# A change to a kernel

A Trainium2 kernel in Tile. Each change is traced through the code before it is run; then its result is given, and at the end why.

## The inputs

From the reference program:

~~~python
D_MODEL = 1024
BATCH = 1
SEQ = 1024
DEPTH = 2
N_MIXERS = 2
N_MLSTM_LAYERS = (DEPTH + 1) // 2
N_CONV_LAYERS = DEPTH // 2
MLSTM_INNER = 2 * D_MODEL
MLSTM_HEADS = 4
MLSTM_HEAD_DIM = MLSTM_INNER // MLSTM_HEADS
QKV_BLOCK = 4
MLSTM_CONV = 4
CHUNK = 64
CONF_KERNEL = 31
D_FF = 2816
FFN_CONV = 3
EPS = 1e-6
kernel_name = "hybrid_mlstm_conformer_convffn_adaln"
_first_inputs = setup_inputs
_narrow_inputs = setup_inputs
~~~

The reference program's inputs, by name, type and shape:

~~~text
x: float32 [1, 1024, 1024]
c: float32 [1, 1024]
ada_w: float32 [2, 1024, 6144]
ada_b: float32 [2, 6144]
norm_mix_g: float32 [2, 1024]
norm_ffn_g: float32 [2, 1024]
final_g: float32 [1024]
mlstm_w_up: float32 [1, 1024, 4096]
mlstm_conv_w: float32 [1, 4, 2048]
mlstm_conv_b: float32 [1, 2048]
mlstm_wq: float32 [1, 512, 4, 4]
mlstm_wk: float32 [1, 512, 4, 4]
mlstm_wv: float32 [1, 512, 4, 4]
mlstm_w_if: float32 [1, 6144, 8]
mlstm_b_if: float32 [1, 8]
mlstm_ln_w: float32 [1, 2048]
mlstm_skip: float32 [1, 2048]
mlstm_w_down: float32 [1, 2048, 1024]
conf_w_pw1: float32 [1, 1024, 2048]
conf_b_pw1: float32 [1, 2048]
conf_dw_w: float32 [1, 31, 1024]
conf_dw_b: float32 [1, 1024]
conf_ln_g: float32 [1, 1024]
conf_ln_b: float32 [1, 1024]
conf_w_pw2: float32 [1, 1024, 1024]
conf_b_pw2: float32 [1, 1024]
ffn_w_up: float32 [2, 1024, 5632]
ffn_conv_w: float32 [2, 3, 5632]
ffn_conv_b: float32 [2, 5632]
ffn_w_down: float32 [2, 2816, 1024]
~~~

## The kernel

This version passes the check below. Parts that the changes do not touch are left out, as marked.

~~~python
from contextlib import ExitStack
from itertools import chain
import concourse.bass as bass
import concourse.tile as tile
from concourse import mybir
from concourse._compat import with_exitstack
F32 = mybir.dt.float32
F32R = mybir.dt.float32r
AF = mybir.ActivationFunctionType
ALU = mybir.AluOpType
PSUM = bass.MemoryType.PSUM
DRAM = bass.MemoryType.DRAM
P = 128
D = 1024
S = 1024
DEPTH = 2
KB = D // P
HS = 512
NHALF = S // HS
INNER = 2048
IB = INNER // P
HEADS = 4
CB = IB // HEADS
DH = INNER // HEADS
NJ = S // P
FF = 2816
FB = FF // P
MK = 4
CK = 31
FK = 3
# ... lines 31 to 72 left out
def trunk(ctx, tc, a):
    nc = tc.nc
    v, sc, gp, pe = nc.vector, nc.scalar, nc.gpsimd, nc.tensor
    dma = nc.sync.dma_start
    main = ctx.enter_context(tc.tile_pool(name="main", bufs=1))
    hpool = ctx.enter_context(tc.tile_pool(name="hpool", bufs=16))
    wpool = ctx.enter_context(tc.tile_pool(name="wpool", bufs=3))
    tpool = ctx.enter_context(tc.tile_pool(name="tpool", bufs=4))
    psum = ctx.enter_context(tc.tile_pool(name="psum", bufs=8, space=PSUM))
    dpool = ctx.enter_context(tc.tile_pool(name="dpool", bufs=1, space=DRAM))
    def phase(name, bufs=1, side=None):
        return tc.tile_pool(name=name, bufs=bufs, side=side, reuse_waits="tile")
    uid = [0]
    def nm(s):
        uid[0] += 1
        return f"{s}_{uid[0]}"
    def ps(shape=(P, HS)):
        return psum.tile(list(shape), F32, tag="ps", name=nm("ps"), padded_shape=[P, HS])
    def t512(dt=F32, tag="t512"):
        return tpool.tile([P, HS], dt, tag=tag, name=nm(tag))
# ... lines 93 to 96 left out
    def pv(name, *idx):
        o, w = PAR[name]
        i = 0
        dims = {
            "ada_b": (DEPTH, 48),
            "gmix": (DEPTH, KB),
            "gffn": (DEPTH, KB),
            "mcw": (MK, IB),
            "fcw": (DEPTH, FK, 2 * FB),
            "fcb": (DEPTH, 2 * FB),
            "dww": (CK, KB),
        }.get(name, (w,))
        for n, k in zip(dims, idx):
            i = i * n + k
        left = 1
        for n in dims[len(idx):]:
            left *= n
            i *= n
        return par[:, o + i : o + i + left]
    def cv(name):
        o, w = CON[name]
        return con[:, o : o + w]
    ones = main.tile([P, P], F32, name="ones")
    gp.memset(ones, 1.0)
# ... lines 121 to 127 stand in the diff
    def raw_tile():
        return wpool.tile([P, 1024], F32, tag="raw", name=nm("raw"))
    def ada_block(layer, b):
        crep, pool, bufs = ada_
        w = pool.tile([P, D], F32, tag="ada", name=nm("ada"), bufs=bufs)
        dma(w, a["ada"][layer, b])
        v.scalar_tensor_tensor(w, w, 1.0, crep, ALU.mult, ALU.mult, accum_out=mod[:, layer, b : b + 1])
        v.tensor_tensor(mod[:, layer, b : b + 1], mod[:, layer, b : b + 1], pv("ada_b", layer, b), ALU.add)
    def scale_of(layer, which, k0, k1):
        g = pv("gmix" if which == 0 else "gffn", layer)
        b = 24 * which + 8
        v.scalar_tensor_tensor(
            sclA[:, layer, which, k0:k1], mod[:, layer, b + k0 : b + k1], 1.0, g[:, k0:k1], ALU.add, ALU.mult
        )
    def ada_part(layer, part):
        for k in range(KB):
            ada_block(layer, 8 * part + k)
        if part in (1, 4):
            scale_of(layer, part // 3, 0, KB)
# ... lines 147 to 165 stand in the diff
            )
    def proj(w, acts):
        o = ps()
        for k in range(len(acts)):
            proj_k(o, w, acts, k, len(acts))
        return o
    def inverse_rms(total):
        r = t512()
        sc.activation(r, total, AF.Sqrt, scale=1.0 / D, bias=epst)
# ... lines 175 to 186 left out
    def htile():
        return hpool.tile([P, 2, HS], F32R, tag="h", name=nm("h"))
    class Norm:
        def __init__(self, x, layer, which):
            self.x, self.layer, self.which = x, layer, which
            self.acts = [[], []]
            self.r = [None, None]
        def affine(self, k):
            layer, which = self.layer, self.which
            b = 24 * which + k
            return sclA[:, layer, which, k : k + 1], mod[:, layer, b : b + 1]
        def stats(self, h):
            if self.r[h] is None:
                self.r[h] = rms_scale(self.x, h * HS)
        def apply(self, h, k):
            if k < len(self.acts[h]):
                return
            A, sh = self.affine(k)
            t = t512()
            v.scalar_tensor_tensor(t, self.x[:, k, h * HS : (h + 1) * HS], A, self.r[h], ALU.mult, ALU.mult)
            hl = htile()
            sc.activation(hl[:, 0], t, AF.Identity, bias=sh)
            v.scalar_tensor_tensor(hl[:, 1], t, sh, hl[:, 0].bitcast(F32), ALU.add, ALU.subtract)
            self.acts[h].append(hl)
        def prepare(self, h):
# ... lines 212 to 217 stand in the diff
            if h:
                for k in range(0, KB, 2):
                    dma(self.x[:, k : k + 2, sl], a["x"][:, k : k + 2, sl])
            o = ps()
            for k in range(KB):
                s = t512()
                sc.activation(s, self.x[:, k, sl], AF.Square)
                if not h:
                    pe.matmul(o, ones, s, start=k == 0, stop=k == KB - 1)
                elif k:
                    gp.tensor_tensor(acc, acc, s, ALU.add)
                else:
                    acc = s
            if h:
                pe.matmul(o, ones, acc, start=True, stop=True)
            self.r[h] = inverse_rms(o)
        def apply(self, h, k):
            if h == 0:
                ada_block(0, 8 + k)
                ada_block(0, k)
                scale_of(0, 0, k, k + 1)
            A, sh = self.affine(k)
            xs = self.x[:, k, h * HS : (h + 1) * HS]
            (v, gp)[h].tensor_tensor(xs, xs, self.r[h], ALU.mult)
            hl = htile()
            sc.activation(hl[:, 0], xs, AF.Identity, scale=A, bias=sh)
            sc.activation(xs, xs, AF.Identity, scale=A, bias=sh)
            (v, gp)[h].tensor_tensor(hl[:, 1], xs, hl[:, 0].bitcast(F32), ALU.subtract)
            self.acts[h].append(hl)
    class Ready:
        def __init__(self, make):
            self.acts = [[], []]
            self.make = make
        def stats(self, h):
            pass
        def apply(self, h, k):
            self.acts[h].append(self.make(h, k))
    class Weights:
        def __init__(self, srcs):
            self.srcs = list(srcs)
            self.tiles = []
        def load(self, n, **kw):
            while len(self.tiles) < min(n, len(self.srcs)):
                self.tiles.append(load_weight(self.srcs[len(self.tiles)], **kw))
        def get(self, i):
            self.load(i + 2)
            return self.tiles[i]
    SKEW = 3
    def up_stream(ws, src, n, lead=3, both=False):
        ws.load(lead)
        first = [ws.tiles[i] for i in range(lead)]
        os = [[ps() for _ in range(lead)] for h in range(NHALF)]
        def lead_step(h, k, who=range(lead)):
            for i in who:
                if 0 <= k < KB:
                    proj_k(os[h][i], first[i], src.acts[h], k, KB)
        src.stats(0)
        if both:
            for k in range(KB + SKEW):
                for h, q in ((0, k), (1, k - SKEW)):
                    if 0 <= q < KB:
                        src.apply(h, q)
                        lead_step(h, q)
                if k == 0:
                    src.stats(1)
        else:
            for k in range(KB + SKEW):
                if k < KB:
                    src.apply(0, k)
                lead_step(0, k, range(lead - 1))
                lead_step(0, k - SKEW, range(lead - 1, lead))
                if k == 2:
                    src.stats(1)
            for k in range(KB):
                src.apply(1, k)
                lead_step(1, k)
        order = [(i, h) for h in range(NHALF) for i in range(lead)]
        if both:
            order.sort()
            order += [(lead, h) for h in range(NHALF)]
            for h in range(NHALF):
                os[h].append(proj(ws.get(lead), src.acts[h]))
        for i, h in order:
            yield i, h, os[h][i]
        for i in range(lead + both, n):
            w = ws.get(i)
            for h in range(NHALF):
                yield i, h, proj(w, src.acts[h])
    def conv_tile(pool, nk):
        u = pool.tile([P, nk - 1 + S], F32, tag="u", name=nm("u"), bufs=3)
        gp.memset(u[:, : nk - 1], 0.0)
        return u
    def causal_conv(pool, u, o, h, taps, bias, nk, bufs):
        c0 = h * HS
        sc.copy(u[:, nk - 1 + c0 : nk - 1 + c0 + HS], o)
        c = pool.tile([P, HS], F32, tag="c", name=nm("c"), bufs=bufs)
        sc.activation(c, o, AF.Identity, scale=taps[nk - 1], bias=bias)
        for i in range(nk - 2, -1, -1):
            v.scalar_tensor_tensor(c, u[:, i + c0 : i + c0 + HS], taps[i], c, ALU.mult, ALU.add)
        return c
# ... lines 318 to 379 stand in the diff
        hn_d = [dpool.tile([P, S], F32, name=f"hn_d{j}") for j in range(IB)]
        v_d = [dpool.tile([NJ, P, DH], F32, name=f"v_d{h}") for h in range(HEADS)]
        rows_d = dpool.tile([2, HEADS, S], F32, name="rows_d")
        if True:
            m4 = keep.tile([P, 2, IB, 4], F32, name="m4")
            biases = keep.tile([P, HEADS, NJ, NJ], F32, name="biases")
            vmean = keep.tile([P, HEADS, NJ], F32, name="vmean")
            mask4 = cv("mask4")
            g2 = k1.tile([P, IB, 9], F32, name="g2")
            g1r = k1.tile([P, 2, IB, 8], F32R, name="g1r")
            gst = [k1.tile([P, P], F32R, name=f"gst{i}") for i in range(2)]
            for g in gst:
                gp.memset(g.bitcast(F32), 0.0)
            grow = k1.tile([16, S], F32, name="grow")
# ... lines 394 to 400 stand in the diff
            with phase("m0", 1) as mp:
                wxt = mp.tile([P, IB * 4 * 4 + 3 * IB * 8 * 4], F32, name="wxt")
                dma(wxt, a["wx"])
                wkx = wxt[:, : IB * 16].rearrange("p (j i o) -> p j i o", j=IB, i=4)
                wif = [
                    wxt[:, IB * 16 + n * IB * 32 : IB * 16 + (n + 1) * IB * 32].rearrange(
                        "p (j g o) -> p j g o", j=IB, g=8
# ... lines 408 to 410 left out
                wq = pv("wq").rearrange("p (j o) -> p j o", j=IB)
# ... lines 412 to 418 left out
                g1 = mp.tile([P, IB, 8], F32, name="g1", bufs=1)
# ... lines 420 to 434 left out
            with ExitStack() as es:
                mp = es.enter_context(phase("m1", 2))
                def post(j, u, xc, xr):
# ... lines 438 to 440 left out
                    for h in range(NHALF):
                        sl = slice(h * HS, (h + 1) * HS)
# ... lines 443 to 458 left out
                    hd, jj = divmod(j, CB)
# ... lines 460 to 501 left out
                def gates():
# ... lines 503 to 522 left out
                    R = HEADS * NJ
# ... lines 524 to 575 left out
                    kt = gpool.tile([1, HEADS, NJ * NJ], F32, name="kt", bufs=1)
                    v.memset(kt, 0.0)
                    for d in range(1, NJ):
# ... lines 579 to 581 left out
                        src = kt[:, :, d - 1 : d - 1 + step * (n - 1) + 1 : step]
# ... lines 583 to 592 left out
                    at = gpool.tile([P, R], F32, name="gat", bufs=1)
# ... lines 594 to 617 left out
            with phase("m2", 2) as mp:
                spilled = (hn_d, xc_d, sz_d)
                early = {}
                def tail(n):
                    early[n, 0] = gated(n, 0, spilled, htile())
                    early[n, 1] = gated(n, 1, spilled, htile())
# ... lines 624 to 626 left out
                stream = up_stream(Weights(a["mdown"][m] for m in range(KB)), Ready(ready), KB, 2)
                stream = chain([next(stream)], stream)
                finish()
        return stream, spilled
    def attention(mp, xc_d, v_d, hn_d, rows_d, m4, biases, vmean, tail):
# ... lines 632 to 634 left out
        def load_keys(hd):
            xr, ms = [], []
            for cc in range(CB):
# ... lines 638 to 647 left out
                r = raw_tile()
                dma(r, xc_d[j])
                ts = [htile() for _ in range(NHALF)]
                for h, t in enumerate(ts):
                    split(r[:, h * HS : (h + 1) * HS], t[:, 0], t[:, 1])
                xr.append(ts)
            heads[hd] = [xr, ms, None]
        def load_values(hd):
            vr = []
            for I2 in range(NJ // 2):
                r = raw_tile()
# ... lines 659 to 673 stand in the diff
            c0 = hf * HS
            mr = mp.tile([P, HS], F32, tag="mr", name=nm("mr"))
            dma(mr, rows_d[0, hd : hd + 1, c0 : c0 + HS].broadcast_to([P, HS]))
            grep = mp.tile([P, HS], F32, tag="grep", name=nm("grep"))
            dma(grep, rows_d[1, hd : hd + 1, c0 : c0 + HS].broadcast_to([P, HS]))
            mdg = mp.tile([P, nJ, P], F32, tag="mdg", name=nm("mdg"))
            v.tensor_tensor(
# ... lines 681 to 683 left out
                ALU.add,
# ... lines 685 to 697 left out
        def scores(hd, hf, I):
# ... lines 699 to 714 left out
            for J in range(vlo // P, nJ):
                Jg = nJ * hf + J
                src = un["mdg"][:, J, :] if Jg == I else un["mr"][:, J * P : (J + 1) * P]
# ... lines 718 to 728 left out
            else:
                acc = un["acc"][:, vlo:]
                gp.tensor_tensor(acc, acc, w[:, vlo:], ALU.add)
            un["pt"][I] = pt
        def values(hd, hf, I):
            vr = heads[hd][2]
            un = units[hd, hf]
            _, tlo = span(hf, I)
            if I == 0:
                un["num"] = [ps() for _ in range(CB)]
            pt = un["pt"].pop(I)
            for cc in range(CB):
# ... lines 741 to 747 stand in the diff
                    )
        def evacuate(hd, hf):
            un = units[hd, hf]
            sq = un["sq"] = t512()
            un["nsb"] = []
            for cc in range(CB):
                t = mp.tile([P, HS], F32, tag="nsb", name=nm("nsb"), bufs=4)
                sc.copy(t, un["num"][cc])
                un["nsb"].append(t)
                s = sq if cc == 0 else t512()
                sc.activation(s, t, AF.Square)
# ... lines 759 to 778 left out
        LAG = 2
# ... lines 780 to 782 left out
        done = None
        for n in range(len(items) + LAG):
            if n < len(items):
                scores(*items[n])
            if n + 2 < len(items):
                hd, hf, I = items[n + 2]
# ... lines 789 to 796 left out
            if n >= LAG:
                hd, hf, I = items[n - LAG]
                values(hd, hf, I)
                if done:
                    finish(*done)
                    done = None
                if I == nJ * (hf + 1) - 1:
                    evacuate(hd, hf)
                    done = (hd, hf)
        return lambda: finish(*done)
    def gated(j, h, spilled, t):
        hn_d, xc_d, sz_d = spilled
        sl = slice(h * HS, (h + 1) * HS)
# ... lines 810 to 815 left out
        sc.activation(xc, xc, AF.Identity, scale=pv("skip", j))
# ... lines 817 to 820 left out
    def mlstm_down(stream, spilled, following):
        L = 0
        x = x_[0]
        gate = lambda m: mod[:, L, 16 + m : 17 + m]
        for k in range(KB):
            dma(x[:, k, :], a["x"][:, k, :])
        with phase("m3", 15) as mp:
            g = [[], []]
            def gate_next(h):
                t = mp.tile([P, 2, HS], F32R, tag="go", name=nm("go"))
                g[h].append(gated(KB + len(g[h]), h, spilled, t))
            for i, h, o in stream:
                residual(o, gate(i), i, h * HS)
                if h and i:
                    gate_next(0)
            gate_next(0)
            for h in range(NHALF):
                for m in range(KB):
                    o = proj(load_weight(a["mdown"][KB + m]), g[h])
                    if h and m == 1:
                        following()
# ... lines 842 to 848 stand in the diff
        ws = Weights([a["pw1"][b] for b in order + tail] + [a["pw2"][m] for h in range(NHALF) for m in range(KB)])
        stream = up_stream(ws, normed, len(order), 2)
        stream = chain([next(stream)], stream)
# ... lines 852 to 858 stand in the diff
        gb2 = yp.tile([P, KB], F32, name="gb2")
        mus = [yp.tile([P, HS], F32, name=f"cmu{h}") for h in range(NHALF)]
        sqs = [yp.tile([P, HS], F32, name="csq0"), None]
        v.tensor_tensor(gb2, mod[:, L, 16:24], pv("bpw2"), ALU.mult)
        def natural(j, h):
            y = ys[j][:, h * HS : (h + 1) * HS]
            if j in ON_PE:
# ... lines 866 to 921 left out
        with phase("conf", 2) as cp:
# ... lines 923 to 932 left out
            def conv_pe(j, U):
                w = raw_tile()[:, : 4 * 36].rearrange("p (g i) -> p g i", i=36)
                dma(w, a["w4"][:, 4 * ON_PE.index(j) : 4 * ON_PE.index(j) + 4])
                taps = cp.tile([P, 2, 4, 36], F32R, tag="w4r", name=nm("w4r"))
# ... lines 937 to 945 left out
            def conv_pe_group(j, u4, taps, g):
                G = 4 * j + g
# ... lines 948 to 985 left out
            def conv_pe_half(j, h):
# ... lines 987 to 989 left out
                for g in range(4):
                    G = 4 * j + g
# ... lines 992 to 1007 left out
                    for q in range(4):
                        sc.activation(
# ... lines 1010 to 1012 left out
                            bias=dwb4[32 * q : 32 * q + 32, G : G + 1],
                        )
                add_sum(j, h)
            def conv_dve(j, u, h, part):
                c0 = h * HS
                y = ys[j][:, c0 : c0 + HS]
                if part == 0:
                    sc.activation(
# ... lines 1021 to 1023 left out
                        scale=pv("dww", CK - 1, j),
                        bias=pv("dwb", j),
# ... lines 1026 to 1032 left out
            os, us, later, slow = {}, {}, [], []
            for i, h, o in stream:
# ... lines 1035 to 1041 left out
                if j in ON_PE:
# ... lines 1043 to 1047 left out
                    s4 = sg.rearrange("p (n r) -> p n r", r=4)
# ... lines 1049 to 1060 left out
                if h == NHALF - 1:
                    if j in ON_PE:
                        u4, taps = conv_pe(j, us[j])
# ... lines 1064 to 1086 left out
            def middle():
                for _ in square_sum(0):
                    pass
                conv_pe_half(p7, 0)
            glu_half(p6, 1, middle)
            first = mean_and_scale(0)
            next(first)
            glu_half(p7, 1, lambda: next(first))
            conv_pe_half(p6, 1)
            for k in range(KB // 2):
# ... lines 1097 to 1108 stand in the diff
        n0 = len(order) + len(tail)
        ws.load(n0 + lead)
        os = [ps() for _ in range(lead)]
        squares, rest = square_sum(1), mean_and_scale(1)
        next(squares)
        for k in range(KB):
            if k >= KB // 2:
                layer_norm(0, k)
            next(squares, None)
            for i in range(lead):
# ... lines 1119 to 1121 left out
        for h in range(NHALF):
            for m in range(KB):
                w = ws.get(n0 + h * KB + m)
                o = os[m] if not h and m < lead else proj(w, s8[h])
                if h and m == 1:
                    following()
                residual(o, mod[:, L, 16 + m : 17 + m], m, h * HS)
                if not h and m >= lead - 1:
                    next(rest, None)
                    if m > lead:
# ... lines 1132 to 1138 stand in the diff
    crep = mk1.tile([P, D], F32, name="crep")
    dma(crep, a["crep"])
    sc.activation(crep, crep, AF.Silu)
    es_x0 = ExitStack()
    xp = es_x0.enter_context(phase("x0"))
    x0 = xp.tile([P, KB, S], F32, name="x0")
    ada_[:] = crep, xp, 5
    for k in range(0, KB, 2):
        dma(x0[:, k : k + 2, :HS], a["x"][:, k : k + 2, :HS])
# ... lines 1148 to 1174 stand in the diff
    def col(t):
        t = t.reshape(-1, t.shape[-1])
        return t.reshape(t.shape[0], -1, P).transpose(2, 0, 1).reshape(P, -1)
    def blocks(w):
        k, m = w.shape
        return w.reshape(k // P, P, m // P, P).transpose(2, 1, 0, 3).reshape(m // P, P, k)
    def small(w):
        return w.reshape(IB, P, 4).transpose(1, 0, 2).reshape(P, IB * 4)
    parts = {
# ... lines 1184 to 1213 left out
    dw = np.zeros((CK + 9, D), np.float32)
    dw[5 : 5 + CK] = f["conf_dw_w"][0]
    w4 = np.stack([dw[r : r + 36] for r in range(4)]).reshape(4, 36, 32, 32)
    dwb4 = np.broadcast_to(f["conf_dw_b"][0].reshape(32, 32).T, (4, 32, 32)).reshape(P, 32)
    mask32 = (np.arange(P)[:, None] % 32 == np.arange(32)[None]).astype(np.float32)
    dwb4 = np.concatenate([dwb4, mask32], axis=1)
    wk = f["mlstm_wk"][0]
    wkx = np.broadcast_to(wk.reshape(IB, 32, 1, 16), (IB, 32, 4, 16)).reshape(IB, P, 16)
    wide = [wkx.transpose(1, 0, 2).reshape(P, -1)]
# ... lines 1223 to 1228 stand in the diff
        "par": par,
        "con": con,
        "wk": small(wk).reshape(P, IB, 4),
        "wx": np.concatenate(wide, axis=1),
        "w4": w4.transpose(0, 3, 2, 1).reshape(P, KB, 4, 36)[:, list(ON_PE)].reshape(P, -1, 36),
        "dwb4": dwb4,
        "ada": f["ada_w"].transpose(0, 2, 1).reshape(DEPTH, 48, P, D),
        "mup": blocks(f["mlstm_w_up"][0]),
        "mdown": np.concatenate([blocks(w) for w in f["mlstm_w_down"][0].reshape(2, 1024, D)]),
# ... lines 1238 to 1244 stand in the diff
    import numpy as np
    import concourse.bacc as bacc
    from concourse.bass_utils import run_bass_kernel_spmd
    arrays = layout(inputs)
    nc = bacc.Bacc("TRN2", target_bir_lowering=False, num_devices=1)
    aps = {
        k: nc.dram_tensor(f"in_{k}", t.shape, mybir.dt.from_np(t.dtype), kind="ExternalInput").ap()
        for k, t in arrays.items()
    }
    aps["out"] = nc.dram_tensor("out_y", (P, KB, S), F32, kind="ExternalOutput").ap()
# ... lines 1255 to 1259 left out
~~~

## The check

Each version is built for the chip and then run in the instruction-level simulator with its race detector on. The run must end, and the outputs must be finite and agree with the reference within bounds. A version can fail by a data race, a semaphore race, a deadlock, NaN or inf, wrong values, a read of memory that it has not written, or a refusal by the build. The simulator fills memory that was never written with NaN and refuses most reads of bytes that still belong to an earlier tile. Tile gives a tile its slot at its first write; tiles of one tag take their slots in the order in which the code first writes them, while other ready work may be reordered; a deadlock over slots is found when the kernel is built.

## Change 1, to the kernel above

~~~diff
--- before.py
+++ after.py
@@ -121,7 +121,13 @@
     epst = main.tile([P, 1], F32, name="epst")
     gp.memset(epst, EPS)
     ident = cv("ident")
-    x_ = []
+    x_, x_es = [None], [None]
+    def open_x(side):
+        x_es[0] = ExitStack()
+        pool = x_es[0].enter_context(phase(nm("xpool"), side=side))
+        x_[0] = pool.tile([P, KB, S], F32, name=nm("x"))
+    def close_x():
+        x_es[0].close()
     mod = main.tile([P, DEPTH, 48], F32, name="mod")
     sclA = main.tile([P, DEPTH, 2, KB], F32, name="sclA")
     ada_ = []
@@ -147,19 +153,25 @@
     def split(raw, out_hi, out_lo, engine=None):
         sc.copy(out_hi, raw)
         (engine or v).tensor_tensor(out_lo, raw, out_hi.bitcast(F32), ALU.subtract)
-    def load_weight(src, tag="wu", pool=wpool, bufs=3, ahead=30, engine=None):
+    def load_weight(src, tag="wu", pool=wpool, bufs=6, ahead=30, engine=None):
         with tc.high_priority(ahead):
             r = raw_tile()
-            dma(r, src)
-            w = pool.tile([P, 2, 1024], F32R, tag=tag, name=nm(tag), bufs=bufs)
-            split(r, w[:, 0], w[:, 1], engine)
-            return w
+            n = src.shape[-1] // 2
+            dma(r[:, : 2 * n], src)
+            w = []
+            for i in range(2):
+                t = pool.tile([P, 2, 512], F32R, tag=tag, name=nm(tag), bufs=bufs)
+                split(r[:, i * n : i * n + n], t[:, 0, :n], t[:, 1, :n], engine)
+                w.append(t)
+            return w, n // P
     PASS = ((0, 0), (0, 1), (1, 0))
     def proj_k(o, w, acts, k, nk):
+        tiles, n = w
+        t, c = tiles[k // n], k % n * P
         for n, (i, j) in enumerate(PASS):
             pe.matmul(
                 o,
-                w[:, i, k * P : (k + 1) * P],
+                t[:, i, c : c + P],
                 acts[k][:, j, :],
                 start=k == 0 and n == 0,
                 stop=k == nk - 1 and n == 2,
@@ -212,6 +224,26 @@
             self.stats(h)
             for k in range(KB):
                 self.apply(h, k)
+    class FfnNorm(Norm):
+        def __init__(self, layer):
+            super().__init__(x_[0], layer, 1)
+            self.spill = dpool.tile([P, KB, S], F32, name=nm("x_d"))
+        def plain(self, h, k):
+            A, sh = self.affine(k)
+            xs = self.x[:, k, h * HS : (h + 1) * HS]
+            v.scalar_tensor_tensor(xs, xs, A, self.r[h], ALU.mult, ALU.mult)
+            sc.activation(xs, xs, AF.Identity, bias=sh)
+            return xs
+        def stats(self, h):
+            for k in range(KB):
+                sl = slice(h * HS, (h + 1) * HS)
+                dma(self.spill[:, k, sl], self.x[:, k, sl])
+            super().stats(h)
+        def apply(self, h, k):
+            xs = self.plain(h, k)
+            hl = htile()
+            split(xs, hl[:, 0], hl[:, 1])
+            self.acts[h].append(hl)
     class FirstNorm(Norm):
         def stats(self, h):
             sl = slice(h * HS, (h + 1) * HS)
@@ -318,62 +350,303 @@
     def residual(o, gate, m, c0):
         xs = x_[0][:, m, c0 : c0 + HS]
         v.scalar_tensor_tensor(xs, o, gate, xs, ALU.mult, ALU.add)
-    def down_one(ws, ins, layer, m, c0):
-        o = ps()
-        n, last = 0, 3 * len(ws) - 1
-        for w, p in zip(ws, ins):
-            for i, j in PASS:
-                pe.matmul(o, w[:, i, m * P : (m + 1) * P], p[:, j, :], start=n == 0, stop=n == last)
-                n += 1
-        residual(o, mod[:, layer, 40 + m : 41 + m], m, c0)
-    def ffn(layer, normed, following):
-        with phase(nm("ffn"), 2) as fp:
-            u, c, p = {}, {}, {}
-            carry = fp.tile([P, 4, FK - 1], F32, name=nm("carry"), bufs=1)
-            def conv_half(b, h, o):
-                taps = [pv("fcw", layer, t, b) for t in range(FK)]
-                c[b, h] = causal_conv(fp, u[b], o, h, taps, pv("fcb", layer, b), FK, 4)
-                j = b % FB
-                if (j, h) in c and (FB + j, h) in c:
-                    g, val = c.pop((j, h)), c.pop((FB + j, h))
-                    sc.activation(g, g, AF.Silu)
-                    v.tensor_tensor(val, g, val, ALU.mult)
-                    p[j, h] = fp.tile([P, 2, HS], F32R, tag="p", name=nm("p"), bufs=6)
-                    split(val, p[j, h][:, 0], p[j, h][:, 1])
-            def downs(js):
-                return [load_weight(a["fdown"][layer, j], "wd", fp, 2) for j in js]
-            def flush(j):
-                ws = downs((j, j + 1))
+    def ring(*parts):
+        slots = [(pool, tag, n) for pool, tag, n in parts for _ in range(n)]
+        at = [0]
+        def take():
+            pool, tag, n = slots[at[0] % len(slots)]
+            at[0] += 1
+            return pool.tile([P, 2, HS], F32R, tag=tag, name=nm(tag), bufs=n)
+        return take
+    def chain_products(o, w, acts, n, first, last):
+        for k in range(n):
+            for q, (i, j) in enumerate(PASS):
+                pe.matmul(
+                    o,
+                    w[:, i, k * P : (k + 1) * P],
+                    acts[k][:, j, :],
+                    start=first and k == 0 and q == 0,
+                    stop=last and k == n - 1 and q == 2,
+                )
+    class Forms:
+        def __init__(self, g, val, take):
+            self.g, self.val, self.take = g, val, take
+            self.raw = [raw_tile(), None]
+            dma(self.raw[0], g)
+        def form(self, name, src):
+            t = self.take()
+            split(src, t[:, 0], t[:, 1])
+            setattr(self, name, t)
+        def early(self):
+            a11, a12 = self.raw[0][:, :HS], self.raw[0][:, HS:]
+            self.form("a11", a11)
+            self.form("a12", a12)
+        def late(self):
+            for _ in self.steps():
+                pass
+        def steps(self):
+            a11, a12 = self.raw[0][:, :HS], self.raw[0][:, HS:]
+            r = self.raw[1] = raw_tile()
+            dma(r, self.val)
+            a21, a22 = r[:, :HS], r[:, HS:]
+            s1 = t512()
+            gp.tensor_tensor(s1, a21, a22, ALU.add)
+            gp.tensor_tensor(a21, a11, a21, ALU.subtract)
+            gp.tensor_tensor(a11, s1, a11, ALU.subtract)
+            gp.tensor_tensor(a12, a12, a11, ALU.subtract)
+            for name, src in (("s1", s1), ("s3", a21), ("s2", a11), ("s4", a12), ("a22", a22)):
+                self.form(name, src)
+                yield
+    PRODUCTS = (("a11", "b11"), ("a12", "b21"), ("s1", "t1"), ("s3", "t3"), ("s2", "t2"), ("s4", "b22"), ("a22", "t4"))
+    class Seven:
+        def __init__(self, forms, right, n):
+            self.forms, self.right, self.n = forms, right, n
+            self.banks = [None] * 7
+        def product(self, q):
+            w, b = PRODUCTS[q]
+            o = self.banks[q] = ps()
+            chain_products(o, getattr(self.forms, w), self.right[b], self.n, True, True)
+    def right_forms(b11, b12, b21, b22, take, done=None):
+        def form(src):
+            t = take()
+            split(src, t[:, 0], t[:, 1])
+            return t
+        out = done or {"b11": form(b11), "b21": form(b21)}
+        gp.tensor_tensor(b11, b12, b11, ALU.subtract)
+        out["t1"] = form(b11)
+        out["b22"] = form(b22)
+        gp.tensor_tensor(b12, b22, b12, ALU.subtract)
+        out["t3"] = form(b12)
+        gp.tensor_tensor(b22, b22, b11, ALU.subtract)
+        out["t2"] = form(b22)
+        gp.tensor_tensor(b21, b21, b22, ALU.subtract)
+        out["t4"] = form(b21)
+        return out
+    HALF = KB // 2
+    CHUNK = 8
+    REST = FB - 2 * CHUNK
+    def ffn(layer, normed, following, side, other):
+        p_d = [dpool.tile([P, S], F32, name=nm("p_d")) for _ in range(FB)]
+        with ExitStack() as es_h:
+            hx = es_h.enter_context(phase(nm("hx"), side=side))
+            with ExitStack() as es_u:
+                ux = es_u.enter_context(phase(nm("ux"), side=side))
+                ffn_up(layer, normed, p_d, hx, ux, es_u, other)
+            open_x(other)
+            for k in range(KB):
+                dma(x_[0][:, k, :], normed.spill[:, k, :])
+            ffn_down(layer, p_d, hx, following, other)
+    def ffn_up(layer, normed, p_d, hx, ux, es_u, other):
+        first = ring((wpool, "wu", 6))
+        pairs = {}
+        def pair(j, take):
+            if j < FB:
+                pairs[j] = Forms(a["fup"][layer, j], a["fup"][layer, FB + j], take)
+                pairs[j].early()
+        LEAD = 2
+        for j in range(LEAD):
+            pair(j, first)
+        right = {"b11": normed.acts[0][:HALF], "b21": normed.acts[0][HALF:]}
+        seven = [Seven(pairs[j], right, HALF) for j in range(LEAD)]
+        u = {}
+        def channel(b, pool=ux):
+            u[b] = pool.tile([P, FK - 1 + S], F32, tag="u", name=nm("u"), bufs=2 + (pool is ux))
+            gp.memset(u[b][:, : FK - 1], 0.0)
+        def part(b, h):
+            return u[b][:, FK - 1 + h * HS : FK - 1 + (h + 1) * HS]
+        def join(j, s):
+            channel(j)
+            sc.copy(part(j, 1), s.banks[0])
+            v.tensor_tensor(part(j, 0), part(j, 1), s.banks[1], ALU.add)
+        for q in range(2):
+            for s in seven:
+                s.product(q)
+        for j, s in enumerate(seven):
+            join(j, s)
+        normed.stats(1)
+        pairs[0].late()
+        near = lambda: htile()
+        far = ring((hx, "hx", 12))
+        x = normed.x
+        at = lambda k, h: x[:, k, h * HS : (h + 1) * HS]
+        for name in ("t1", "t3", "b22", "t2", "t4"):
+            right[name] = []
+        def form(name, src, take):
+            t = take()
+            split(src, t[:, 0], t[:, 1])
+            right[name].append(t)
+        def sub(out, p, q):
+            gp.tensor_tensor(out, p, q, ALU.subtract)
+        for k in range(HALF):
+            normed.plain(1, k)
+            sub(at(k, 0), at(k, 1), at(k, 0))
+            form("t1", at(k, 0), near)
+        for k in range(HALF):
+            normed.plain(1, HALF + k)
+            sub(at(k, 1), at(HALF + k, 1), at(k, 1))
+            form("t3", at(k, 1), near)
+        for k in range(HALF):
+            form("b22", at(HALF + k, 1), far)
+            sub(at(HALF + k, 1), at(HALF + k, 1), at(k, 0))
+            form("t2", at(HALF + k, 1), far)
+        for k in range(HALF):
+            sub(at(HALF + k, 0), at(HALF + k, 0), at(HALF + k, 1))
+            form("t4", at(HALF + k, 0), far)
+        close_x()
+        rx = es_u.enter_context(phase(nm("rx"), side=other))
+        more = ring((wpool, "wu", 6), (rx, "wx", 3))
+        def conv(b, h):
+            taps = [pv("fcw", layer, t, b) for t in range(FK)]
+            c = rx.tile([P, HS], F32, tag="c", name=nm("c"), bufs=4)
+            sc.activation(c, part(b, h), AF.Identity, scale=taps[FK - 1], bias=pv("fcb", layer, b))
+            c0 = h * HS
+            for i in range(FK - 2, -1, -1):
+                v.scalar_tensor_tensor(c, u[b][:, i + c0 : i + c0 + HS], taps[i], c, ALU.mult, ALU.add)
+            return c
+        def tail(j, s, q):
+            if q in (0, 1, 3):
+                return
+            g, val = j, FB + j
+            o = s.banks
+            g0, g1 = part(g, 0), part(g, 1)
+            if q == 2:
+                s.gates = [conv(g, 0)]
+                channel(val, rx if j % 2 == 0 else ux)
+                sc.copy(part(val, 1), o[2])
+                return
+            v0, v1 = part(val, 0), part(val, 1)
+            if q == 4:
+                v.tensor_tensor(g1, g1, o[4], ALU.add)
+                v.tensor_tensor(v0, g1, o[3], ALU.add)
+                gp.tensor_tensor(g1, g1, v1, ALU.add)
+                gp.tensor_tensor(v1, v1, v0, ALU.add)
+            elif q == 5:
+                v.tensor_tensor(g1, g1, o[5], ALU.add)
+                s.gates.append(conv(g, 1))
+            elif q == 6:
+                v.tensor_tensor(v0, v0, o[6], ALU.add)
+                for h in range(NHALF):
+                    c = conv(val, h)
+                    sc.activation(s.gates[h], s.gates[h], AF.Silu)
+                    v.tensor_tensor(c, s.gates[h], c, ALU.mult)
+                    dma(p_d[j][:, h * HS : (h + 1) * HS], c)
+                del u[g], u[val]
+        steps = pairs[1].steps()
+        for q in range(2, 7):
+            next(steps)
+            for j, s in enumerate(seven):
+                s.product(q)
+                tail(j, s, q)
+        pair(LEAD, more)
+        pairs[LEAD].late()
+        for j in range(LEAD, FB):
+            s = Seven(pairs.pop(j), right, HALF)
+            for q in range(7):
+                s.product(q)
+                if q == 0:
+                    pair(j + 1, more)
+                if q == 1:
+                    join(j, s)
+                if q == 4 and j + 1 < FB:
+                    pairs[j + 1].late()
+                tail(j, s, q)
+    def ffn_down(layer, p_d, hx, following, other):
+        x = x_[0]
+        gate = lambda m: mod[:, layer, 40 + m : 41 + m]
+        with phase(nm("dx"), side=other) as dx:
+            take = ring((wpool, "wu", 6), (dx, "wx", 2))
+            far = ring((hx, "hx", 12))
+            for c in range(2):
+                forms = {}
+                def pair(m):
+                    if m < KB:
+                        forms[m] = Forms(a["fdownS"][layer, c, m], a["fdownS"][layer, c, m + 1], take)
+                        forms[m].early()
+                right = {name: [] for name in ("b11", "b21", "t1", "t3", "b22", "t2", "t4")}
+                s = None
+                for q in range(CHUNK // 2):
+                    r = []
+                    for i in range(2):
+                        r.append(raw_tile())
+                        dma(r[i], p_d[CHUNK * c + 2 * q + i])
+                    n = [0]
+                    def form():
+                        n[0] += 1
+                        return htile() if n[0] in (1, 2, 3, 5) else far()
+                    f = right_forms(r[0][:, :HS], r[0][:, HS:], r[1][:, :HS], r[1][:, HS:], form)
+                    for name in right:
+                        right[name].append(f[name])
+                    if q == 0:
+                        pair(0)
+                        forms[0].late()
+                        s = Seven(forms[0], right, CHUNK // 2)
+                        s.banks[:4] = [ps() for _ in range(4)]
+                    for z in range(4):
+                        w, b = PRODUCTS[z]
+                        t = getattr(s.forms, w)
+                        for y, (i, k) in enumerate(PASS):
+                            pe.matmul(
+                                s.banks[z],
+                                t[:, i, q * P : (q + 1) * P],
+                                right[b][q][:, k, :],
+                                start=q == 0 and y == 0,
+                                stop=q == CHUNK // 2 - 1 and y == 2,
+                            )
+                for m in range(0, KB, 2):
+                    if m:
+                        s = Seven(forms.pop(m), right, CHUNK // 2)
+                    kt = []
+                    for q in range(7):
+                        if m or q > 3:
+                            s.product(q)
+                        if q == 4:
+                            pair(m + 2)
+                        if q == 5 and m + 2 < KB:
+                            forms[m + 2].late()
+                        o = s.banks
+                        if q in (0, 2):
+                            kt.append(dx.tile([P, HS], F32, tag="kt", name=nm("kt"), bufs=2))
+                            sc.copy(kt[-1], o[q])
+                        if q in (0, 1):
+                            residual(o[q], gate(m), m, 0)
+                        elif q == 4:
+                            k1, k5 = kt
+                            v.tensor_tensor(k1, k1, o[4], ALU.add)
+                            residual(k1, gate(m), m, HS)
+                            residual(k5, gate(m), m, HS)
+                            v.tensor_tensor(k1, k1, o[3], ALU.add)
+                            residual(k1, gate(m + 1), m + 1, 0)
+                            gp.tensor_tensor(k5, k5, k1, ALU.add)
+                            residual(k5, gate(m + 1), m + 1, HS)
+                        elif q == 5:
+                            residual(o[5], gate(m), m, HS)
+                        elif q == 6:
+                            residual(o[6], gate(m + 1), m + 1, 0)
+            acts = [[], []]
+            def last(h):
+                j = FB - REST + len(acts[h])
+                r = raw_tile()[:, :HS]
+                dma(r, p_d[j][:, h * HS : (h + 1) * HS])
+                t = htile()
+                split(r, t[:, 0], t[:, 1])
+                acts[h].append(t)
+            ws = Weights([a["fdownP"][layer, m] for _ in range(NHALF) for m in range(KB)])
+            lead = 3
+            ws.load(lead)
+            os = [ps() for _ in range(lead)]
+            for k in range(REST):
+                last(0)
+                for i in range(lead):
+                    proj_k(os[i], ws.tiles[i], acts[0], k, REST)
+            for h in range(NHALF):
                 for m in range(KB):
-                    for h in range(NHALF):
-                        down_one(ws, [p[j, h], p[j + 1, h]], layer, m, h * HS)
-            order = [b for j in range(FB) for b in (j, FB + j)]
-            cut = 2 * (FB - 2)
-            ws = Weights([a["fup"][layer, b] for b in order + order[cut:]])
-            for i, h, o in up_stream(ws, normed, cut):
-                b = order[i]
-                if h == 0:
-                    u[b] = conv_tile(fp, FK)
-                conv_half(b, h, o)
-                if h == NHALF - 1 and b >= FB and b % 2 == FB % 2 and b > FB:
-                    flush(b - FB - 2)
-            tail = (FB - 4, FB - 2)
-            for h in range(NHALF):
-                for i, b in enumerate(order[cut:]):
-                    o = proj(ws.get(cut + h * 4 + i), normed.acts[h])
-                    if h and i == 0:
+                    w = ws.get(h * KB + m)
+                    o = os[m] if not h and m < lead else proj(w, acts[h])
+                    if h and m == 1:
                         following()
-                    u[b] = conv_tile(fp, FK)
-                    edge = u[b][:, HS : HS + FK - 1]
-                    if h:
-                        gp.tensor_copy(edge, carry[:, i])
-                    conv_half(b, h, o)
-                    if not h:
-                        gp.tensor_copy(carry[:, i], edge)
-                for j in tail:
-                    wd = downs((j, j + 1))
-                    for m in range(KB):
-                        down_one(wd, [p[j, h], p[j + 1, h]], layer, m, h * HS)
+                    residual(o, gate(m), m, h * HS)
+                    if not h and m >= 1 and len(acts[1]) < REST:
+                        last(1)
     def mlstm(normed, x0, keep, k1, es1, es_x0):
         xc_d = [dpool.tile([P, S], F32, name=f"xc_d{j}") for j in range(IB)]
         sz_d = [dpool.tile([P, S], F32, name=f"sz_d{j}") for j in range(IB)]
@@ -394,7 +667,7 @@
             gtok = k1.tile([P, NJ, 8], F32, name="gtok")
             lead = 3
             ws = Weights([a["mup"][j] for j in range(2 * IB)])
-            ws.load(1, tag="wux", pool=ada_[1], bufs=1, ahead=0, engine=gp)
+            ws.load(1, tag="wux", pool=ada_[1], bufs=2, ahead=0, engine=gp)
             ws.load(lead, ahead=0, engine=gp)
             stream = up_stream(ws, normed, 2 * IB, lead, True)
             stream = chain([next(stream)], stream)
@@ -659,15 +932,12 @@
                 r3 = r.rearrange("p (i c) -> p i c", i=2)
                 dma(r3, v_d[hd][2 * I2 : 2 * I2 + 2].rearrange("i s c -> s i c"))
                 pool, tag = ((wpool, "wu"), (mp, "vr"))[I2 % 2]
-                t = pool.tile([P, 2, 2, DH], F32R, tag=tag, name=nm("vr"), bufs=3)
                 for i in range(2):
-                    I = 2 * I2 + i
-                    b = vmean[:, hd, I : I + 1]
-                    sc.activation(t[:, 0, i], r3[:, i], AF.Identity, bias=b)
-                    v.scalar_tensor_tensor(
-                        t[:, 1, i], r3[:, i], b, t[:, 0, i].bitcast(F32), ALU.add, ALU.subtract
-                    )
-                vr.append(t)
+                    t = pool.tile([P, 2, DH], F32R, tag=tag, name=nm("vr"), bufs=6)
+                    b = vmean[:, hd, 2 * I2 + i : 2 * I2 + i + 1]
+                    sc.activation(t[:, 0], r3[:, i], AF.Identity, bias=b)
+                    v.scalar_tensor_tensor(t[:, 1], r3[:, i], b, t[:, 0].bitcast(F32), ALU.add, ALU.subtract)
+                    vr.append(t)
             heads[hd][2] = vr
         def queries(hd, hf):
             xr, ms, _ = heads[hd]
@@ -741,7 +1011,7 @@
                 for n, (i, j) in enumerate(PASS):
                     pe.matmul(
                         un["num"][cc][:, tlo:],
-                        vr[I // 2][:, i, I % 2, cc * P : (cc + 1) * P],
+                        vr[I][:, i, cc * P : (cc + 1) * P],
                         pt[:, j, tlo:],
                         start=I == 0 and n == 0,
                         stop=I == nJ * (hf + 1) - 1 and n == 2,
@@ -842,7 +1112,7 @@
                     residual(o, gate(m), m, h * HS)
                     if not h:
                         gate_next(1)
-    def conformer(normed, es_x, following):
+    def conformer(normed, following):
         L = 1
         order = [b for j in range(KB - len(PE_HALF)) for b in (j, KB + j)]
         tail = [b for h in range(NHALF) for j in PE_HALF for b in (j, KB + j)]
@@ -852,7 +1122,7 @@
         x_d = dpool.tile([P, KB, S], F32, name="x_d")
         for k in range(KB):
             dma(x_d[:, k, :], x_[0][:, k, :])
-        es_x.close()
+        close_x()
         es_y = ExitStack()
         yp = es_y.enter_context(phase("cy", side="right"))
         ys = [yp.tile([P, S], F32, name=f"cy{j}") for j in range(KB)]
@@ -1097,12 +1367,11 @@
                 layer_norm(0, k)
             conv_pe_half(p7, 1)
         def reload_x():
-            xpool = ctx.enter_context(phase("xpool2"))
+            open_x("left")
             zp = es_y.enter_context(phase("cz", side="right"))
             sqs[1] = zp.tile([P, HS], F32, name="csq1")
-            x_[0] = x = xpool.tile([P, KB, S], F32, name="x2")
             for k in range(KB):
-                dma(x[:, k, :], x_d[:, k, :])
+                dma(x_[0][:, k, :], x_d[:, k, :])
         reload_x()
         x = x_[0]
         lead = 3
@@ -1132,7 +1401,6 @@
                         for k in ((), (0, 1), (2, 3, 4), (5, 6, 7))[m - lead - 1]:
                             layer_norm(1, k)
         es_y.close()
-        return x
     es0, es1 = ExitStack(), ExitStack()
     mkeep = es0.enter_context(phase("mkeep"))
     mk1 = es1.enter_context(phase("mk1"))
@@ -1148,27 +1416,24 @@
     normed = FirstNorm(x0, 0, 0)
     stream, spilled = mlstm(normed, x0, mkeep, mk1, es1, es_x0)
     es0.close()
-    es_x = ExitStack()
-    xpool = es_x.enter_context(phase("xpool"))
-    x = xpool.tile([P, KB, S], F32, name="x")
-    x_.append(x)
-    n1 = Norm(x, 0, 1)
-    mlstm_down(stream, spilled, lambda: n1.prepare(0))
-    n2 = Norm(x, 1, 0)
-    ffn(0, n1, lambda: n2.prepare(0))
-    n3 = []
-    def begin_ffn():
-        n3.append(Norm(x_[0], 1, 1))
-        n3[0].prepare(0)
-    x = conformer(n2, es_x, begin_ffn)
+    open_x("right")
+    norms = [FfnNorm(0)]
+    mlstm_down(stream, spilled, lambda: norms[0].prepare(0))
+    def begin(make):
+        norms.append(make())
+        norms[-1].prepare(0)
+    ffn(0, norms[0], lambda: begin(lambda: Norm(x_[0], 1, 0)), "left", "right")
+    conformer(norms[1], lambda: begin(lambda: FfnNorm(1)))
     def final(c0):
+        x = x_[0]
         r = rms_scale(x, c0)
         for k in range(KB):
             xs = x[:, k, c0 : c0 + HS]
             v.scalar_tensor_tensor(xs, xs, pv("gfin")[:, k : k + 1], r, ALU.mult, ALU.mult)
             dma(a["out"][:, k, c0 : c0 + HS], xs)
-    ffn(1, n3[0], lambda: final(0))
+    ffn(1, norms[2], lambda: final(0), "right", "left")
     final(HS)
+    close_x()
 def layout(inp):
     import numpy as np
     f = {k: np.asarray(t) for k, t in inp.items()}
@@ -1223,6 +1488,7 @@
     wif = f["mlstm_w_if"][0].reshape(3, IB, 32, 4, 8).transpose(0, 1, 2, 4, 3)
     wif = np.broadcast_to(wif[:, :, :, None], (3, IB, 32, 4, 8, 4)).reshape(3, IB, P, 32)
     wide += [w.transpose(1, 0, 2).reshape(P, -1) for w in wif]
+    down = f["ffn_w_down"].reshape(DEPTH, FB, P, D)
     arrays = {
         "x": f["x"][0].T.reshape(KB, P, S).transpose(1, 0, 2),
         "crep": np.broadcast_to(f["c"], (P, D)),
@@ -1238,7 +1504,8 @@
         "pw1": blocks(f["conf_w_pw1"][0]),
         "pw2": blocks(f["conf_w_pw2"][0]),
         "fup": np.stack([blocks(w) for w in f["ffn_w_up"]]),
-        "fdown": f["ffn_w_down"].reshape(DEPTH, FB, P, D),
+        "fdownS": down[:, :16].reshape(DEPTH, 2, 4, 2, P, KB, P).transpose(0, 1, 5, 4, 3, 2, 6).reshape(DEPTH, 2, KB, P, D),
+        "fdownP": down[:, 16:].reshape(DEPTH, FB - 16, P, KB, P).transpose(0, 3, 2, 1, 4).reshape(DEPTH, KB, P, -1),
     }
     return {k: np.ascontiguousarray(t) for k, t in arrays.items()}
 def kernel(**inputs):
~~~

### Trace

1. The hunks, in order.
 - `x_`, `open_x`, `close_x`: x moves to reopenable pools with a side.
 - `load_weight`: two `[P, 2, 512]` tiles, tag `wu`, 6 slots (was 3 of twice the size). `proj_k` indexes `tiles[k // n]`.
 - `FfnNorm`: spills x to DRAM, normalizes x in place.
 - `ffn`: seven-product block multiply. The tags in its new pools are `hx` (12), `wx` (3, then 2), `u` (3 in ux, 2 in rx), `c` (4, in rx) and `kt` (2); it also uses `raw`, `h`, `wu`, `t512` and `ps`.
 - `wux` gets 2 slots; the `vr` tiles are halved, 6 per tag.
 - `conformer`, the end of `trunk`, and `layout` (`fdownS`, `fdownP`) follow.

2. `load_weight`: for 1024 columns n = 512, and each tile carries 4 blocks. For k = 5, `tiles[1]`, c = 128: right. For `fdownP`, 6·128 = 768 columns, n = 384, 3 blocks per tile; `t[:, 0, :n]` is written and only those columns are read. `c` is computed before the inner loop reuses the name n. Six 4 KiB slots equal the former three of 8 KiB. Closed.

3. Algebra. `steps` gives s1 = a21+a22, s3 = a11−a21, s2 = s1−a11, s4 = a12−s2. On the right: t1 = b12−b11, t3 = b22−b12, t2 = b22−t1, and t4 = b21−t2, the negative of the usual form. In `tail`, q = 4: g1 = P1+P6, v0 = g1+P7, then g1 += P5 and v1 = P5+v0. At q = 5, g1 gains s4·b22; at q = 6, v0 gains the negated product by addition. All four outputs are right. The in-place order in `ffn_up` gives the same terms: at(k,0) becomes t1, at(k,1) t3, at(4+k,1) t2, at(4+k,0) t4. Each vector add reads at most one PSUM operand, as the Trainium skill's PSUM page requires, and the gp operations read SBUF only.

4. `layout`: `fdownS` columns are e·512 + q·128 + o with e the parity of j. `ffn_down` takes r[0] = p_d[8c+2q] and r[1] = the next one, so b11 and b21 match a11 and a12. `fdownP` columns are j·128 + o, matching `last`. Values close.

5. x lifetime. `stats(h)` copies the half to `spill` before `plain` overwrites it; `stats(1)` in `ffn_up` follows every residual of the earlier phase. `ffn` opens a new x and loads it from the spill before `ffn_down`'s residuals. `norms` is filled as FfnNorm(0), Norm, FfnNorm(1), and read as 0, 1, 2. Closed.

6. `h` slots: acts[0] hold 8, t1 and t3 take 8, total 16. `far` takes 4+4+4 = 12 of 12. In `ffn_down` forms 1, 2, 3 and 5 give 16 `h` over four q, and the other three give 12 `hx`. Each total fits exactly.

7. `raw` slots, 3: pair 0 and pair 1 hold one each; `pairs[0].late()` takes the third, then both of pair 0 free as the forms finish. `pairs[1].steps()` takes one of those. No cycle.

8. `wu` in the two-pair start, ring of 6: p0.a11, p0.a12, p1.a11, p1.a12, then p0.s1, p0.s3. p0.s2 needs p0.a11's slot, whose product q = 0 was written earlier; p0.s4 and p0.a22 take p0.a12 and p1.a11, also done. p1.s1 takes p1.a12. At q = 3 p1.s3 takes p0.s1, used at q = 2; at q = 6 p1.a22 takes p1.s3, used at q = 3. Closed. In the later loop of 9 slots, late item 6 replaces the previous pair's item 4, used at q = 4, just before `late()`. In `ffn_down`, 8 slots, item 6 replaces item 5, and `late()` comes after product 5. Closed.

9. PSUM: the start takes four banks, freed by `join`. Then two banks per q, with the q = 3 pair held into q = 4: four at most, of 8. Closed.

10. `u`: ux holds u[0], u[1] and val 1 (`j % 2 == 0` false), rx holds val 0. ux has 3 slots, rx 2. For j = 2, `join` takes u[0]'s slot after tail(0, 5). Closed.

11. `c`: do four slots carry two pairs at once? `c = rx.tile([P, HS], F32, tag="c", name=nm("c"), bufs=4)`. The first loop is `for q in range(2, 7)` with both `seven` members inside each q. Its trips:
 - q = 2: `s.gates = [conv(g, 0)]` for j = 0 and j = 1: tiles c1, c2.
 - q = 3 returns at once; q = 4 makes no `c`.
 - q = 5: `s.gates.append(conv(g, 1))` for j = 0 and j = 1: tiles c3, c4.
 - q = 6, j = 0, h = 0: `c = conv(val, h)` asks for c5.

 All four slots are taken. s0.gates = [c1, c3]; s1.gates = [c2, c4].

12. Which of c1 to c4 can be released before c5's first write? c1 is read by `sc.activation(s.gates[h], s.gates[h], AF.Silu)` and by `v.tensor_tensor(c, s.gates[h], c, ALU.mult)`, where `c` is c5 itself. So c1 is held until the multiply that needs c5. c3's last reader is the h = 1 multiply, which needs c6. c2 and c4 are read only in tail(1, s1, 6), whose own `conv(val, ...)` tiles come after c5 and c6 in tag order.

 c5 is first written by `sc.activation(c, part(b, h), ...)` in `conv`, which must wait for a slot. Every slot's release depends on an instruction that depends on that write. Reordering cannot help: the dependency c5 → multiply → release of c1 → c5 is in the data, and tiles of one tag are first written in code order.

13. Does the steady loop share it? For j ≥ 2 one pair has two gates; c for h = 0 is the third tile, and c for h = 1 the fourth, with gates[0] already free. Four suffice there. Only the LEAD = 2 start overfills the tag, and it runs unconditionally in `ffn(0)`.

14. Space: visible pools in `ffn_up` come to 64 (h) + 36 (wpool) + 8 (`t512`) + 32 (x) + 48 (hx) + about 12 (ux), near 200 KiB against about 208 usable on the skill's SBUF page. The rx pool, about 28 KiB, goes into x's released 32 KiB. The sizes of `par` and `con` are in lines left out, so the total cannot be formed; a refusal for space remains possible, not shown.

15. Weighing: values, spills, rings, banks and lifetimes close. The `c` tag cycle is certain on every schedule: five tiles are live at once in four slots at the first q = 6. Forecast: the build finds a slot deadlock.

Verdict before the run: it deadlocks (chance of passing: 4 in 100).

### Result

The version deadlocked.

~~~text
DeadlockException: Deadlock detected!
Tile u_1383_8588 (needed by I-8589, InstMemset from kernel.py::454) is waiting for a slot of tag 'u' of pool 'rx_1291' (bufs=2); all of that tag's slots are held by u_1297_8004, u_1337_8276.
Tile c_1314_8149 (needed by I-8150, InstActivation from kernel.py::501) is waiting for a slot of tag 'c' of pool 'rx_1291' (bufs=4); all of that tag's slots are held by c_1296_8000, c_1299_8020, c_1309_8110, c_1311_8128.
Tile u_1360_8432 (needed by I-8433, InstMemset from kernel.py::454) is waiting for a slot of tag 'u' of pool 'ux_1241' (bufs=3); all of that tag's slots are held by u_1300_8024, u_1334_8255, u_1357_8411.
Tile wu_1392_8636 (needed by I-8637, InstTensorCopy from kernel.py::154) is waiting for a slot of tag 'wu' of pool 'wpool' (bufs=6); all of that tag's slots are held by wu_1367_8474, wu_1368_8477, wu_1369_8480, wu_1377_8548, wu_1378_8551, wu_1388_8624.
Tile ps_1385_8604 (needed by I-8605, InstMatmult from kernel.py::364) is waiting for a slot of tag 'ps' of pool 'psum' (bufs=8); all of that tag's slots are held by ps_1358_8415, ps_1361_8435, ps_1370_8487, ps_1372_8505, ps_1375_8533, ps_1379_8554, ps_1381_8571, ps_1384_8591.
Tile raw_1422_8858 (needed by I-8859, InstDMACopy from kernel.py::375) is waiting for a slot of tag 'raw' of pool 'wpool' (bufs=3); all of that tag's slots are held by raw_1386_8617, raw_1399_8702, raw_1409_8773.
If the tiles on a line above must be live at the same time, raise bufs= for their tag or give some of them another tag.
  line 1522, in kernel: with tile.TileContext(nc) as tc:
~~~

## Trying a fix

Steps 11 and 12 found this fault. The message's `c_1314_8149`, at the activation in `conv`, is their c5; `c_1296_8000`, `c_1299_8020`, `c_1309_8110` and `c_1311_8128` are the four gate tiles. The other waiting lines likely follow from it. The repair tried here supplies a fifth slot.

~~~diff
--- before.py
+++ after.py
@@ -498,5 +498,5 @@
         def conv(b, h):
             taps = [pv("fcw", layer, t, b) for t in range(FK)]
-            c = rx.tile([P, HS], F32, tag="c", name=nm("c"), bufs=4)
+            c = rx.tile([P, HS], F32, tag="c", name=nm("c"), bufs=5)
             sc.activation(c, part(b, h), AF.Identity, scale=taps[FK - 1], bias=pv("fcb", layer, b))
             c0 = h * HS
~~~

With five slots c5 can be written beside the four gates. Its multiply releases c1 for c6, and the next multiply releases c3. The rx pool grows by 2 KiB, from about 28 to about 30 KiB, still under the 32 KiB that x releases. The `u`, `wu`, `ps` and `raw` orders recount without a cycle. A fault in later phases, or in values that never ran, is the remaining risk. Chance of passing: 83 in 100.

The patched version passed the check.

The patched version passed, so five `c` slots suffice for the two-pair start and `rx` fits with 2 KiB more; it was not run on a chip. A fifth slot in the tag is one repair and not the only one that would do: the message also offers another tag for some of the tiles. The patch cures the fault for the check: the tag cycle is gone rather than hidden. It gives up those 2 KiB per partition and nothing of the change, and adds no ordering. The later loop, with one pair at a time, needs no mending. The run does not show how much space is left.

## Why change 1 failed

The rule is that a slot is held until its tile's last access. If those accesses wait for a further tile of the same full tag, no order frees one. First writes in code order come from the check's description; release at the last access is how Tile works. Before the change, `conv_half` multiplied a channel pair as soon as both of its tiles existed for one half, so at most three `c` tiles were live in four slots.

On a chip. The build stops while the instructions are being ordered, so no program exists and nothing reaches a chip.

The trace in hindsight. Steps 11 and 12 decided it. Step 10's count stands: u[0], u[1] and val 1 fill the three slots of ux, and val 0 is in rx. Step 9 stands too: the start's four banks are read by `join`, bank 2 is copied at q = 2, and `o[3]` is held until q = 4, so at most four are live. The patched version settles step 14's open doubt about space, which rested on left-out sizes: one more 2 KiB `c` slot still fits.

To carry over. When a loop carries several work items through each stage, count the tiles of each tag that live from an early stage to a late one for all of those items, plus the tile that the late stage must write before any is released.
